# A change to a kernel

A Trainium2 kernel in raw Bass. Each change is traced through the code before it is run; then its result is given, and at the end why.

## The inputs

From the reference program:

~~~python
D_MODEL = 1024
BATCH = 1
SEQ = 1024
DEPTH = 1
MIX_WIDTH = D_MODEL
ATT_WIDTH = MIX_WIDTH // 2
RNN_WIDTH = MIX_WIDTH - ATT_WIDTH
N_ATT_HEADS = 4
ATT_HEAD_DIM = ATT_WIDTH // N_ATT_HEADS
QK_DIM = ATT_HEAD_DIM // 2
N_RNN_BLOCKS = 8
RNN_BLOCK = RNN_WIDTH // N_RNN_BLOCKS
CONV_WIDTH = 4
LRU_C = 8.0
N_GROUPS = 4
EXPERTS_PER_GROUP = 8
N_EXPERTS = N_GROUPS * EXPERTS_PER_GROUP
TOP_K = 2
EXPERT_FF = D_MODEL // 2
Q_BLOCK = 128
MOE_CHUNK = 128
NORM_EPS = 1e-6
HEAD_NORM_EPS = 1e-5
IN_COLS = 3 * ATT_WIDTH + 2 * RNN_WIDTH
kernel_name = 'hymba_diffattn_rglru_hiermoe'
_drawn_inputs = setup_inputs
def setup_inputs(seed: int = 0) -> dict:
    key = jax.random.key(seed)
    ks = jax.random.split(key, 24)
    f32 = jnp.float32
    nrm = lambda k, shape, scale: jax.random.normal(k, shape, f32) * scale
    u = jax.random.uniform(ks[12], (DEPTH, RNN_WIDTH), f32, 0.9, 0.999)
    sa = u ** (1.0 / LRU_C)
    return {
        'x': jax.random.normal(ks[0], (BATCH, SEQ, D_MODEL), f32),
        'mix_norm_w': 1.0 + nrm(ks[1], (DEPTH, D_MODEL), 0.02),
        'w_in': nrm(ks[2], (DEPTH, D_MODEL, IN_COLS), D_MODEL ** -0.5),
        'lambda_q1': nrm(ks[3], (DEPTH, QK_DIM), 0.1),
        'lambda_k1': nrm(ks[4], (DEPTH, QK_DIM), 0.1),
        'lambda_q2': nrm(ks[5], (DEPTH, QK_DIM), 0.1),
        'lambda_k2': nrm(ks[6], (DEPTH, QK_DIM), 0.1),
        'head_norm_w': 1.0 + nrm(ks[7], (DEPTH, ATT_HEAD_DIM), 0.02),
        'conv_w': nrm(ks[8], (DEPTH, CONV_WIDTH, RNN_WIDTH), CONV_WIDTH ** -0.5),
        'conv_b': nrm(ks[9], (DEPTH, RNN_WIDTH), 0.01),
        'w_rgate': nrm(ks[10], (DEPTH, N_RNN_BLOCKS, RNN_BLOCK, RNN_BLOCK), RNN_BLOCK ** -0.5),
        'b_rgate': nrm(ks[11], (DEPTH, RNN_WIDTH), 0.01),
        'w_igate': nrm(ks[13], (DEPTH, N_RNN_BLOCKS, RNN_BLOCK, RNN_BLOCK), RNN_BLOCK ** -0.5),
        'b_igate': nrm(ks[14], (DEPTH, RNN_WIDTH), 0.01),
        'lru_lambda': jnp.log(sa) - jnp.log1p(-sa),
        'w_out': nrm(ks[15], (DEPTH, MIX_WIDTH, D_MODEL), MIX_WIDTH ** -0.5),
        'ffn_norm_w': 1.0 + nrm(ks[16], (DEPTH, D_MODEL), 0.02),
        'w_router_group': nrm(ks[17], (DEPTH, D_MODEL, N_GROUPS), D_MODEL ** -0.5),
        'b_router_group': nrm(ks[18], (DEPTH, N_GROUPS), 0.01),
        'w_router_expert': nrm(ks[19], (DEPTH, D_MODEL, N_EXPERTS), D_MODEL ** -0.5),
        'b_router_expert': nrm(ks[20], (DEPTH, N_EXPERTS), 0.01),
        'w_exp_gate': nrm(ks[21], (DEPTH, N_EXPERTS, D_MODEL, EXPERT_FF), D_MODEL ** -0.5),
        'w_exp_up': nrm(ks[22], (DEPTH, N_EXPERTS, D_MODEL, EXPERT_FF), D_MODEL ** -0.5),
        'w_exp_down': nrm(ks[23], (DEPTH, N_EXPERTS, EXPERT_FF, D_MODEL), EXPERT_FF ** -0.5),
        'final_norm_w': 1.0 + nrm(jax.random.fold_in(key, 99), (D_MODEL,), 0.02),
    }
def setup_inputs(seed=0):
    import zlib
    import numpy as np
    out = dict(_drawn_inputs(seed))
    spreads = {}
    factors = {'lambda_q2': 35.024,
     'b_rgate': 35.199,
     'b_igate': 33.283,
     'b_router_group': 3.235,
     'b_router_expert': 4.45,
     'final_norm_w': 8.156}
    for name, (base, spread) in spreads.items():
        noise = np.random.default_rng([zlib.crc32(name.encode()), seed]).standard_normal(out[name].shape)
        drawn = base * np.exp(spread * noise) if base else spread * noise
        out[name] = __import__('jax').numpy.asarray(drawn.astype(out[name].dtype))
    for name, factor in factors.items():
        out[name] = (out[name] * factor).astype(out[name].dtype)
    return out
~~~

## The kernel

This version passes the check below. Parts that the changes do not touch are left out, as marked.

~~~python
from contextlib import ExitStack
import concourse.bass as bass
from concourse import mybir
P = 128
F32 = mybir.dt.float32
F32R = mybir.dt.float32r
I32 = mybir.dt.int32
U32 = mybir.dt.uint32
ALU = mybir.AluOpType
ACT = mybir.ActivationFunctionType
AX = mybir.AxisListType
SEQ = 1024
D = 1024
KT = D // P
TT = SEQ // P
HALF = 512
HEADS = 4
DH = 128
QK = 64
CT = 4
# ... lines 21 to 23 left out
NG = 4
# ... lines 25 to 28 left out
NX = SEQ * 2 // P - 1
# ... lines 30 to 34 left out
        self.eng, self.own = eng, own
# ... lines 36 to 41 left out
        self.sem, self.count = sem, 0
def span(start, n):
    return slice(start, start + n) if isinstance(start, int) else bass.ds(start, n)
def split_products(pe, out, lh, ll, rh, rl, start, stop):
    nc_mm = pe.matmul
    for o, h in zip(out, range(len(out))):
        nc_mm(o, lh, rh[h], start=start, stop=False)
    for o, h in zip(out, range(len(out))):
        nc_mm(o, lh, rl[h], start=False, stop=False)
    for o, h in zip(out, range(len(out))):
        last = nc_mm(o, ll, rh[h], start=False, stop=stop)
    return last
# ... lines 54 to 56 left out
    at = (f % 2) * HALF + (f // 2 + 1) * P
    return slice(at, at + P)
ROW_WIDTH = [(TT - s) * P for s in range(TT)]
def score_products(pe, ps_s, q_of, k_of, s):
    qt = slice((TT - 1 - s) * P, (TT - s) * P)
    for lo in range(0, ROW_WIDTH[s], HALF):
        cols = slice(lo, min(lo + HALF, ROW_WIDTH[s]))
        for n, (q_part, k_part) in enumerate(((0, 0), (0, 1), (1, 0))):
            for c in range(2):
                rows = slice(QK * c, QK * c + QK)
                mm = pe.matmul(ps_s[c][:, cols], q_of(q_part, rows, qt), k_of(k_part, rows, cols),
                               start=n == 0, stop=n == 2)
    return mm
def project_and_recur(nc, io, persist):
    mixT, qkvT, ident = persist["mixT"], persist["qkvT"], persist["ident"]
    with ExitStack() as ctx:
        sb = lambda name, shape, dt=F32: ctx.enter_context(nc.sbuf_tensor(name, shape, dt))
        sem = lambda name: ctx.enter_context(nc.semaphore(name))
# ... lines 75 to 79 left out
        q_parts, k_parts = persist["q_parts"], persist["k_parts"]
# ... lines 81 to 88 left out
        prob, ahead_raw, ahead_first = (persist[n] for n in ("prob", "ahead_raw", "ahead_first"))
# ... lines 90 to 93 left out
        rows = sb("rows", [32, P])
# ... lines 95 to 98 left out
        ps = [ctx.enter_context(nc.psum_tensor(f"ps_proj{n}", [P, 2, HALF], F32)) for n in range(2)]
        ps_t = [ctx.enter_context(nc.psum_tensor(f"ps_turn{n}", [P, 2, HALF], F32)) for n in range(2)]
# ... lines 101 to 287 left out
        def _(dve):
# ... lines 289 to 298 left out
            def low(i, c):
                dve.wait_ge(hi_out, i * 2 + (c + 1))
                at = span(i * 2 * P + c * P, P)
# ... lines 302 to 312 left out
            def convolve(t):
# ... lines 314 to 317 left out
                for back in (1, 2, 3):
                    at = t + 4 * (3 - back)
# ... lines 320 to 402 left out
            dve.tensor_tensor(ahead_first[1], ahead_raw, ahead_first[0].bitcast(F32), ALU.subtract).then_inc(low_here, 1)
        @block.tensor
        def _(pe):
# ... lines 406 to 415 left out
            def part(n, c, h, ks):
# ... lines 417 to 429 left out
            pe.transpose(ps_t[0][:, 0, 0:32], rows[:, :], ident[0:32, 0:32]).then_inc(chan_t, 1)
# ... lines 431 to 449 left out
            for c in range(2):
                part(c + 1, c, 1, range(KT)).then_inc(proj_done, 1)
# ... lines 452 to 455 left out
            for j in range(TT):
                out = ps[j % 2][:, (j // 2) % 2]
                pe.wait_ge(proj_out, 11 if j == 0 else max(12, 9 + j))
                for k in range(KT):
# ... lines 460 to 463 left out
                    mm = pe.matmul(out, hT_lo[:, k, tokens], wv_hi[:, :, k], start=False, stop=k == KT - 1)
                mm.then_inc(proj_done, 1)
                if FIRST_AT <= j < FIRST_AT + EARLY:
                    pe.wait_ge(first_split, 2)
                    pe.wait_ge(gates_read, CT + 1)
                    need(pe, first_read, 2 * (j - FIRST_AT))
                    score_products(pe, [bank[:, :, :].rearrange("p a n -> p (a n)") for bank in ps_t],
                                   lambda part, rows, cols: q_parts[rows, 0, part, cols],
                                   lambda part, rows, cols: k_parts[rows, 0, part, cols], j - FIRST_AT).then_inc(first_scores, 1)
AHEAD = 4 * (HEADS - 1)
def attend(nc, io, persist):
    mixT, qkvT, ident, head_ss = (persist[n] for n in ("mixT", "qkvT", "ident", "head_ss"))
    with ExitStack() as ctx:
        sb = lambda name, shape, dt=F32: ctx.enter_context(nc.sbuf_tensor(name, shape, dt))
        sem = lambda name: ctx.enter_context(nc.semaphore(name))
        q_parts, k_parts = persist["q_parts"], persist["k_parts"]
        v_nat = persist["v_nat"]
        hT_hi, hT_lo = persist["hT"]
        prob, ahead_raw, ahead_first = (persist[n] for n in ("prob", "ahead_raw", "ahead_first"))
        raw_here, high_here, low_here = (persist[n] for n in ("raw_here", "high_here", "low_here"))
        attT = qkvT[:, 6]
        ahead_w = nc.alloc_sbuf_tensor_at("ahead_w", [P, 2, 2, KT, P], F32R, offset=persist["raw_at"])
# ... lines 486 to 492 stand in the diff
        ps_o = ctx.enter_context(nc.psum_tensor("ps_o", [P, HALF], F32))
        ps_a = ctx.enter_context(nc.psum_tensor("ps_a", [P, HALF], F32))
        bias_ready = persist["bias_ready"]
        ahead_done = sem("ahead_done")
# ... lines 497 to 499 left out
        scores_read = sem("scores_read")
# ... lines 501 to 511 left out
        width = [(TT - s) * P for s in range(TT)]
# ... lines 513 to 519 left out
        def behind(h, s, k):
            head, e = (h, s - k) if s >= k else (h - 1, s - k + TT)
# ... lines 522 to 524 left out
        def part_of(parts, buffer, part, rows=slice(0, P), cols=slice(0, SEQ)):
            return parts[rows, span(buffer, 1), part, cols].rearrange("p o n -> p (o n)")
        def ahead_weight(f):
            return ahead_first if f == 0 else [ahead_w[:, f % 2, side] for side in range(2)]
        def ahead_home(g, part):
            parts = (q_parts, k_parts)[g // 2 % 2]
            return parts[:, (g // 4 + 1) % 2, part, g % 2 * HALF:(g % 2 + 1) * HALF]
# ... lines 532 to 537 stand in the diff
            for f in range(2, AHEAD // 2):
                sp.wait_ge(low_here, f)
# ... lines 540 to 546 stand in the diff
            for h in range(1, HEADS):
                pool.wait_ge(bias_ready, h)
                if h > 1:
# ... lines 550 to 555 stand in the diff
                step = h * TT + s
                if at := behind(h, s, 3):
                    n, head, e = at
                    act.wait_ge(pv_done, n + 1)
                    act.activation(mixT[:, head + 4, tile_of[e] * P:tile_of[e] * P + P], ps_o[:, 0:DH], ACT.Copy,
                                   scale=inv_sum[:, e, 0:1]).then_inc(out_scaled, 1)
                if at := behind(h, s, 2):
                    n, head, e = at
                    act.wait_ge(turned, n + 1)
                    need(act, pv_done, n)
                    act.activation(attT[:, 0:width[e]], ps_t[:, 0:width[e]], ACT.Copy).then_inc(turned_out, 1)
                if at := behind(h, s, 0):
                    n, head, e = at
                    for c in range(2):
                        act.wait_ge(scores_read, 2 * n + c + 3)
# ... lines 571 to 574 left out
                if (g := LAST_AT.get(step)) is not None:
                    act.wait_ge(ahead_done, g + 1)
                    need(act, scores_done, g // 4 * TT)
                    act.activation(ahead_home(g, 0), ps_a[:, :], ACT.Copy).then_inc(ahead_high, 1)
                if f := SPLIT_AT.get(step):
# ... lines 580 to 585 stand in the diff
                    need(act, out_squared, n - 1)
                    act.activation(junk[:, n % 2], mixT[:, head + 4, tile_of[e] * P:tile_of[e] * P + P], ACT.Square,
                                   accum_out=head_ss[:, span(head * TT + tile_of[e], 1)]).then_inc(out_squared, 1)
# ... lines 589 to 591 left out
        def _(dve):
            link = Link(dve, dve_own)
            dve.sem_inc(scores_read, 2 + 2 * EARLY)
            dve.sem_inc(att_ready, EARLY)
            def emit(h, s):
                step = h * TT + s
                if (g := LAST_AT.get(step - 1)) is not None:
                    dve.wait_ge(ahead_high, g + 1)
                    dve.tensor_tensor(ahead_home(g, 1), ps_a[:, :], ahead_home(g, 0).bitcast(F32),
                                      ALU.subtract).then_inc(ahead_out, 1)
                if at := behind(h, s, 0):
                    n, head, e = at
                    if s == 0:
                        dve.wait_ge(bias_ready, h + 1)
# ... lines 606 to 612 stand in the diff
                    dve.wait_ge(exp_done, n + 1)
                    link(dve.reciprocal(inv_sum[:, e, :], row_sum[:, e, :]))
                    link(dve.scalar_tensor_tensor(out=coef[:, e:e + 1], in0=row_sum[:, e, 0:1], scalar=lam[:, 5:6],
                                                  in1=inv_sum[:, e, 1:2], op0=ALU.mult, op1=ALU.mult))
                    dve.scalar_tensor_tensor(out=prob[:, n % 3, 0, 0:width[e]], in0=prob[:, n % 3, 1, 0:width[e]],
                                             scalar=coef[:, e:e + 1], in1=prob[:, n % 3, 0, 0:width[e]],
                                             op0=ALU.mult, op1=ALU.add).then_inc(att_ready, 1)
                if f := SPLIT_AT.get(step):
                    dve.wait_ge(high_here, f + 1)
                    dve.tensor_tensor(ahead_weight(f)[1], ahead_raw, ahead_weight(f)[0].bitcast(F32),
                                      ALU.subtract).then_inc(low_here, 1)
            pipeline(emit)
        @block.tensor
        def _(pe):
            pe.sem_inc(scores_done, EARLY)
            chunks = [(g, k) for g in range(AHEAD) for k in range(KT)]
            def scores(h, s):
                if s == 0:
# ... lines 631 to 637 stand in the diff
                high, low = ahead_weight(g // 2)
                if k == 0:
                    pe.wait_ge(low_here, g // 2 + 1)
                    need(pe, ahead_out, g)
                tokens = slice(g % 2 * HALF, (g % 2 + 1) * HALF)
                mm = split_products(pe, [ps_a[:, :]], high[:, k], low[:, k], [hT_hi[:, k, tokens]], [hT_lo[:, k, tokens]],
                                    k == 0, k == KT - 1)
                if k == KT - 1:
                    mm.then_inc(ahead_done, 1)
            def emit(h, s):
                if behind(h, s, 0):
                    scores(h, s)
                if at := behind(h, s, 3):
                    n, head, e = at
                    pe.wait_ge(turned_out, n + 1)
                    need(pe, out_scaled, n)
                    for k in range(TT - e):
                        mm = pe.matmul(ps_o[:, 0:DH], attT[:, k * P:(k + 1) * P],
                                       v_nat[:, k, head * DH:(head + 1) * DH],
                                       start=k == 0, stop=k == TT - e - 1)
                    mm.then_inc(pv_done, 1)
                if at := behind(h, s, 2):
                    n, head, e = at
                    pe.wait_ge(att_ready, n + 1)
                    need(pe, turned_out, n)
# ... lines 663 to 668 stand in the diff
def need(eng, sem, value):
    if not isinstance(value, int) or value > 0:
        eng.wait_ge(sem, value)
TILES = range(TT)
KB = 1024
def by_expert(cols):
# ... lines 675 to 677 left out
def mix_and_route(nc, io, persist, ctx):
    mixT, ident, head_ss, head_w = (persist[n] for n in ("mixT", "ident", "head_ss", "head_w"))
    entries, gates, extra, m = (persist[n] for n in ("entries", "gates", "extra", "main_sems"))
    hn_d, x2_d, qkvT = (persist[n] for n in ("hn_d", "x2_d", "qkvT"))
    sb = lambda name, shape, dt=F32: ctx.enter_context(nc.sbuf_tensor(name, shape, dt))
    sem = lambda name: ctx.enter_context(nc.semaphore(name))
# ... lines 684 to 728 left out
    persist["entry5"], persist["y_entry5"] = sb("entry5", [P, 2], I32), sb("y_entry5", [P, 2], I32)
    at = persist["moe_at"] = (nc.sbuf_base + 63) // 128 * 128 + 64
# ... lines 731 to 744 stand in the diff
    over = here("over", [P, NE, TT - 1], 113)
    before_wide = here("before_wide", [P, 2 * TT, NE], 100)
    before = here("before", [P, NX, NE], 102)
    persist["x5_sb"] = here("x5_sb", [P, 2, D], 104)
    ps_y = persist["ps"][0:2]
    ps_h = persist["ps"][2]
    ps_c, ps_r = (persist["ps"][3][:, a] for a in range(2))
    AT_LOGITS, AT_POS, AT_ENTRY = 0, 64, 128
    small_in = sem("small_in")
    x_in = [sem(f"x3_in{n}") for n in range(2)]
    x2_out = [sem(f"x2_out{n}") for n in range(2)]
    hn_out = [sem(f"hn_out{n}") for n in range(2)]
# ... lines 757 to 768 stand in the diff
    hn_ready = sem("hn_ready")
    x2_turned = sem("x2_turned")
# ... lines 771 to 790 left out
    k_order = [4, 5, 6, 7, 0, 1, 2, 3]
    def sync(sp):
# ... lines 793 to 805 left out
        for n in TILES:
            if n + 2 < TT:
                load_x(n + 2)
            if n == TT - 1:
                sp.wait_ge(c_split, 2 * TT)
                for half in range(2):
                    load_gate_up(sp, io, persist, m, expert_of(1), 1, half)
            sp.wait_ge(x2_ready, n + 1)
            sp.dma_start(x2_d[n * P:(n + 1) * P, :], x2_sb[:, n % 2]).then_inc(x2_out[n % 2], 16)
# ... lines 815 to 825 left out
    def gpsimd(pool):
# ... lines 827 to 834 left out
        pool.iota(entry[:, :, :], [[SEQ, 2], [P, TT]], base=1, channel_multiplier=1, **f).then_inc(set_up, 1)
# ... lines 836 to 842 left out
    def scalar(act):
        link = Link(act, act_own)
        def c_rnn(n):
            need(act, y_done, n - 1)
            act.activation(c_hi[:, n % 2, 4:8], mixT[:, 0:4, n * P:(n + 1) * P], ACT.Copy).then_inc(c_high, 1)
        def c_heads(n):
            act.wait_ge(c_turned, n + 1)
# ... lines 850 to 856 stand in the diff
            link(act.activation(hn_sb[:, n % 2], x2_sb[:, n % 2], ACT.Square, accum_out=stat[:, 0, n:n + 1]))
            act.activation(stat[:, 1, n:n + 1], stat[:, 0, n:n + 1], ACT.Sqrt, bias=eps[:, 1:2],
                           scale=1.0 / D).then_inc(root_ready, 1)
        def turned(n):
            act.wait_ge(x2_turned, n + 1)
# ... lines 862 to 880 stand in the diff
        turned(TT - 1)
    def gate_parts(act):
# ... lines 883 to 886 left out
    def vector(dve):
        link = Link(dve, dve_own)
        dve.wait_ge(persist["wout_in"], 32)
        link(dve.tensor_scalar(head_w[:, :], head_w[:, :], 1.0 - LAM_INIT, None, ALU.mult))
        def heads(n):
            need(dve, c_turned, n - 1)
            for h in range(HEADS):
                ins = dve.scalar_tensor_tensor(out=heads_n[:, n % 2, h * DH:(h + 1) * DH],
                                               in0=mixT[:, 4 + h, n * P:(n + 1) * P],
                                               scalar=head_r[:, h * TT + n:h * TT + n + 1], in1=head_w[:, :],
                                               op0=ALU.mult, op1=ALU.mult)
            ins.then_inc(heads_ready, 1)
        def rest_rnn(n):
            dve.wait_ge(c_high, n * 2 + 1)
# ... lines 901 to 914 stand in the diff
            dve.wait_ge(x_in[n % 2], n // 2 * 16 + 16)
            need(dve, x2_out[n % 2], n // 2 * 16)
            need(dve, x2_turned, n - 1)
            dve.tensor_tensor(x2_sb[:, n % 2], ps_y[n % 2][:, :, :].rearrange("p a n -> p (a n)"), x_sb[:, n % 2],
                              ALU.add).then_inc(x2_ready, 1)
# ... lines 920 to 963 left out
        def enter(n):
# ... lines 965 to 967 left out
                dve.sem_inc(entered, 1)
                return
# ... lines 970 to 985 stand in the diff
            dve.tensor_scalar(by_chunk(w_rt[:, k, NG:]), by_expert(w_rt_in[:, k, NG:]), norm_t[:, k:k + 1], None,
                              ALU.mult)
# ... lines 988 to 990 left out
        dve.wait_ge(set_up, 13)
        for n in range(TT + 1):
# ... lines 993 to 1000 stand in the diff
                if n > 1:
                    locate(n - 2)
                    enter(n - 2)
                if n + 1 < TT:
                    rest_rnn(n + 1)
                    rest_heads(n + 1)
# ... lines 1007 to 1037 left out
        dve.tensor_tensor(gates[:, 1, :], gates[:, 1, :], diff[:, 0, :], ALU.subtract).then_inc(gates_ready, 1)
# ... lines 1039 to 1076 left out
                                      op0=ALU.mult, op1=ALU.add))
        dve.tensor_copy(extra[:, 0:NX], slot_f[:, 0, 0:NX]).then_inc(extras_listed, 1)
    def tensor(pe):
# ... lines 1080 to 1096 stand in the diff
        def turn_x2(n):
            pe.wait_ge(x2_ready, n + 1)
            need(pe, x2T_ready, n)
            for k in range(KT):
                mm = pe.transpose(ps_h[:, k // 4, (k % 4) * P:(k % 4 + 1) * P], x2_sb[:, n % 2, k * P:(k + 1) * P], ident[:, :])
            mm.then_inc(x2_turned, 1)
        def router(n):
# ... lines 1104 to 1108 left out
            for k in range(KT):
                mm = pe.matmul(ps_r[:, AT_LOGITS:AT_LOGITS + NG + NE], x2T[:, n % 2, k], w_rt[:, k], start=k == 0, stop=k == KT - 1)
            mm.then_inc(routed, 1)
# ... lines 1112 to 1116 left out
            pe.matmul(ps_r[:, AT_POS:AT_POS + NE], earlier[:, :], both[:, :], start=False, stop=True).then_inc(counted, 1)
        def gather_entries(n):
            for w in range(2):
# ... lines 1120 to 1143 stand in the diff
        def idle_products(times):
            for _ in range(times):
                pe.matmul(ps_y[1][:, 1, 0:P], ident[:, :], ident[:, :], start=True, stop=True)
# ... lines 1147 to 1157 left out
    def overflow_products(pe):
        pe.wait_ge(placed, 2 * TT + 1)
        for n in range(2 * TT):
            mm = pe.matmul(ps_r[:, AT_ENTRY:AT_ENTRY + NX], at_extra[:, n], in_extra[:, n], start=n == 0, stop=n == 2 * TT - 1)
        mm.then_inc(found_sums, 1)
# ... lines 1163 to 1169 left out
    if isinstance(s, int) and s in (0, NE):
# ... lines 1171 to 1205 left out
def experts(nc, io, persist, ctx):
# ... lines 1207 to 1210 left out
    at = persist["moe_at"]
    here = lambda name, shape, kb, dt=F32: nc.alloc_sbuf_tensor_at(name, shape, dt, offset=at + kb * KB)
    sem = lambda name: ctx.enter_context(nc.semaphore(name))
# ... lines 1214 to 1238 left out
    def high(act, q, n, r, u, par):
        if n is not None:
            need(act, q.units_done, n - (RING - 1))
        act.activation(two(w_hi, r), raw_unit(u, par), ACT.Copy).then_inc(q.split_high, 1)
# ... lines 1243 to 1266 left out
    def turn_x(pe, q, par):
        for k in range(KT):
            mm = pe.transpose(ps_t[:, k // 4, (k % 4) * P:(k % 4 + 1) * P], x_sb[:, par, k * P:(k + 1) * P], ident[:, :])
        mm.then_inc(q.x_turned, 1)
    def turn_first(pe):
        for k in range(KT):
            mm = pe.transpose(ps_t[:, k // 4, (k % 4) * P:(k % 4 + 1) * P], x_sb[:, 0, k * P:(k + 1) * P], ident[:, :])
# ... lines 1274 to 1302 left out
    def turn_h(pe, q, n):
        pe.wait_ge(q.h_ready, n + 1)
        for f in range(FT):
            mm = pe.transpose(ps_t[:, 0, f * P:(f + 1) * P], h_sb[:, f * P:(f + 1) * P], ident[:, :])
# ... lines 1307 to 1321 left out
    AHEAD = 4
# ... lines 1323 to 1340 left out
    def load_steps(sp, emit):
        at = lambda s: expert_of(s) if s < NE else None
# ... lines 1343 to 1350 left out
        return (u if isinstance(s, int) and s in (0, NE) else u - FT) % RING
    def more_chunks(eng, body, after=None, ahead=None):
# ... lines 1353 to 1363 left out
    def sync(sp):
        def emit(s, half, par, down_of, gate_up_of):
            if has(s, -2):
                for part in range(2):
                    sp.wait_ge(m.split_low, unit_number(s, (part + 1) * KT // 2))
# ... lines 1369 to 1390 left out
    def gpsimd(pool):
        def step(n, par):
# ... lines 1393 to 1397 left out
        pool.indirect_dma_start(out=x_sb[:, 0], out_offset=None, in_=hn_rows,
                                in_offset=bass.IndirectOffsetOnAxis(ap=entries[:, 0:1], axis=0),
                                bounds_check=2 * SEQ - 1, oob_is_err=False).then_inc(m.x_in[0], 16)
# ... lines 1401 to 1408 left out
        for n in range(NE - 4, NE):
            pool.wait_ge(m.y_ready, n + 1)
            pool.indirect_dma_start(out=y_d, in_=y_sb[:, n % 2], in_offset=None,
                                    out_offset=bass.IndirectOffsetOnAxis(ap=entries[:, n:n + 1], axis=0),
                                    bounds_check=2 * SEQ - 1, oob_is_err=False).then_inc(m.y_out[n % 2], 16)
# ... lines 1414 to 1419 left out
    def scalar(act):
# ... lines 1421 to 1424 left out
        def emit(s, half, par):
            for u in range(UNITS):
                if u == x_unit(s) and has(s):
# ... lines 1428 to 1439 stand in the diff
                ending = isinstance(s, int) and s == NE
                if u == KT + 2 and ending:
# ... lines 1442 to 1461 left out
        def chunk(j):
            x_high(act, x, j, 0)
            for part in range(2):
                act.wait_ge(x.gu_in[0][part], j * 32 + 32)
# ... lines 1466 to 1572 left out
def combine(nc, io, persist, out, ctx):
    gates, stat, eps, at = (persist[n] for n in ("gates", "stat", "norm_eps", "moe_at"))
    x2_sb = x2_all(persist)
# ... lines 1576 to 1578 left out
    sem = lambda name: ctx.enter_context(nc.semaphore(name))
# ... lines 1580 to 1591 left out
    ident, ps = persist["ident"], persist["ps"]
# ... lines 1593 to 1615 left out
    def load_again(sp):
        sp.dma_start(x2_sb, persist["x2_d"].rearrange("(t p) n -> p t n", p=P)).then_inc(again_in, 16)
# ... lines 1618 to 1648 left out
    def sums(pe):
# ... lines 1650 to 1655 left out
        def weighed(t):
            pe.wait_ge(y_in[t], 32)
            for h in range(2):
                mm = pe.matmul(bank_of[t][:, h], gate_at[:, t // 2], y_second[:, t, h * HALF:(h + 1) * HALF],
                               start=False, stop=True)
            mm.then_inc(sums_done, 1)
# ... lines 1662 to 1686 left out
    def squares(act):
        link = Link(act, act_own)
        link(act.activation(stat[:, 1, 0:1], eps, ACT.Sqrt))
        for t in TILES:
            act.wait_ge(sums_done if t in bank_of else sum_ready, t // 2 + 1)
            link(act.activation(y_second[:, t], summed(t), ACT.Square, accum_out=stat[:, 0, t:t + 1]))
            act.activation(stat[:, 1, t:t + 1], stat[:, 0, t:t + 1], ACT.Sqrt, bias=eps,
                           scale=1.0 / D).then_inc(root_ready, 1)
    return dict(load_x2=load_x2, let_go=let_go, load_first=load_first, load_second=load_second, load_again=load_again, store=store, await_again=await_again, sums=sums,
                add_first=add_first, add_again=add_again, finish=finish, squares=squares)
def build(nc, io, out):
    with ExitStack() as ctx:
        persist = {
            "ident": ctx.enter_context(nc.sbuf_tensor("ident", [P, P], F32)),
        }
        persist["head_ss"] = ctx.enter_context(nc.sbuf_tensor("head_ss", [P, HEADS * TT], F32))
        persist["head_w"] = ctx.enter_context(nc.sbuf_tensor("head_w", [P, DH], F32))
        persist["gates"] = ctx.enter_context(nc.sbuf_tensor("gates", [P, 2, TT], F32))
# ... lines 1705 to 1708 left out
        persist["lam_loaded"] = ctx.enter_context(nc.semaphore("lam_loaded"))
        persist["bias_ready"] = ctx.enter_context(nc.semaphore("bias_ready"))
        persist["extra"] = ctx.enter_context(nc.sbuf_tensor("extra", [P, NX + 1], I32))
        persist["x2_d"] = nc.dram_tensor("x2_d", (SEQ, D), F32).ap()
        persist["hn_d"] = nc.dram_tensor("hn_d", (2, SEQ, D), F32).ap()
        persist["y_d"] = nc.dram_tensor("y_d", (2 * SEQ, D), F32).ap()
# ... lines 1715 to 1721 stand in the diff
        persist["v_nat"] = qkvT[:, 8:12].rearrange("p t n -> p (t n)").rearrange("p (k n) -> p k n", n=HALF)
        persist["prob"] = nc.alloc_sbuf_tensor_at("prob", [P, 3, 2, SEQ], F32, offset=nc.sbuf_base - 12 * SEQ * 4)
        persist["ahead_raw"] = qkvT[:, 7].rearrange("p (k n) -> p k n", n=P)
        for name in ("raw_here", "high_here", "low_here"):
            persist[name] = ctx.enter_context(nc.semaphore(name))
        mix_at = persist["mix_at"] = nc.sbuf_base
        persist["wout_at"] = mix_at + 76672
        with nc.sbuf_tensor("mixT", [P, 2 * CT, SEQ], F32) as mixT:
            persist["mixT"] = mixT
            parts_at = persist["parts_at"] = nc.sbuf_base
            with nc.sbuf_tensor("q_parts", [P, 2, 2, SEQ], F32R) as q_parts, \
                    nc.sbuf_tensor("k_parts", [P, 2, 2, SEQ], F32R) as k_parts:
                persist["q_parts"], persist["k_parts"] = q_parts, k_parts
                persist["ahead_first"] = [k_parts[:, 1, side].rearrange("p (k n) -> p k n", n=P) for side in range(2)]
                persist["scratch"] = [nc.alloc_sbuf_tensor_at(f"scratch{n}", [P, 2, SEQ], F32, offset=parts_at + n * 4 * SEQ * 4)
                                      for n in range(2)]
                project_and_recur(nc, io, persist)
                attend(nc, io, persist)
            gate_up_0 = qkvT[:, 0:KT].rearrange("p t n -> p (t n)").rearrange("p (w k n) -> p w k n", w=2, k=KT)
            gate_up_1 = nc.alloc_sbuf_tensor_at("gate_up_1", [P, 2, KT, FF], F32, offset=mix_at)
            with ExitStack() as moe:
                persist["ps"] = [moe.enter_context(nc.psum_tensor(f"ps_moe{n}", [P, 2, HALF], F32)) for n in range(4)]
                mixing = mix_and_route(nc, io, persist, moe)
                down_1 = nc.alloc_sbuf_tensor_at("down_1", [P, FT, D], F32, offset=persist["moe_at"] + 64 * KB)
                persist["gu_raw"], persist["d_raw"] = [gate_up_0, gate_up_1[:, :, :, :]], [qkvT[:, KT:KT + FT], down_1[:, :, :]]
                persist["tail"] = combine(nc, io, persist, out, moe)
                moving = experts(nc, io, persist, moe)
                block = moe.enter_context(nc.Block("moe"))
# ... lines 1750 to 1778 left out
    arrays, io = {}, {}
# ... lines 1780 to 1782 left out
        io[name] = nc.dram_tensor(f"in_{name}", a.shape, mybir.dt.from_np(a.dtype), kind="ExternalInput").ap()
# ... lines 1784 to 1787 left out
~~~

## The check

Each version is built for the chip and then run in the instruction-level simulator with its race detector on. The run must end, and the outputs must be finite and agree with the reference within bounds. A version can fail by a data race, a semaphore race, a deadlock, NaN or inf, wrong values, a read of memory that it has not written, or a refusal by the build. The simulator fills memory that was never written with NaN and refuses most reads of bytes that still belong to an earlier tile. The race detector takes semaphore waits and drains, with what follows from them, as order. Queue order serves between TensorE's matmuls and transposes, except in the row-tile case below; on another engine it does not order a compute instruction's write after an earlier compute instruction's read, whatever the distance. It also counts as data races, when nothing orders them, two engines on one PSUM bank and 32-partition quadrant, reads included; two matmuls from different row tiles of one tiling mode into one bank and quadrant; and two Pool instructions in which different Q7 cores both read or both write the same 16 partitions, the cores being counted from each operand's start partition. A wait on an engine's compute instruction covers its earlier compute instructions. Most reads of SBUF or PSUM bytes last written under another tensor's name are refused, padding included.

## Change 1, to the kernel above

~~~diff
--- before.py
+++ after.py
@@ -486,7 +486,14 @@
         bias_odd = nc.alloc_sbuf_tensor_at("bias_odd", [P, SEQ], F32, offset=persist["free_at"])
         junk = nc.alloc_sbuf_tensor_at("junk", [P, 2, DH], F32, offset=persist["free_at"] + SEQ * 4)
         bias = [persist["bias8"][:, :], bias_odd[:, :]]
+        moe_at = persist["wout_at"] - 32 * KB
         wout_raw = persist["wout_raw"] = nc.alloc_sbuf_tensor_at("wout_raw", [P, KT, D], F32, offset=persist["wout_at"])
+        wout_lo = persist["wout_lo"] = nc.alloc_sbuf_tensor_at("wout_lo", [P, KT, D], F32R, offset=persist["wout_at"])
+        rnn_hi = persist["rnn_hi"] = nc.alloc_sbuf_tensor_at("wout_rnn_hi", [P, CT, D], F32R, offset=moe_at + 64 * KB)
+        c_hi = persist["c_hi"] = nc.alloc_sbuf_tensor_at("c_hi", [P, 2, KT, P], F32R, offset=moe_at + 24 * KB)
+        c_lo = persist["c_lo"] = nc.alloc_sbuf_tensor_at("c_lo", [P, 2, KT, P], F32R, offset=moe_at + 92 * KB)
+        wout_rnn_in, wout_high, wout_split, c_high, c_split = (
+            persist[n] for n in ("wout_rnn_in", "wout_high", "wout_split", "c_high", "c_split"))
         neg_max, row_sum, inv_sum, coef, lam = (persist[n] for n in ("neg_max", "row_sum", "inv_sum", "coef", "lam"))
         ps_s = [ctx.enter_context(nc.psum_tensor(f"ps_s{c}", [P, SEQ], F32)) for c in range(2)]
         ps_t = ctx.enter_context(nc.psum_tensor("ps_t", [P, SEQ], F32))
@@ -532,6 +539,13 @@
         CHUNKS_AT = [0, 0] + [KT] * 4 + [KT // 2] * 16
         ends = [sum(CHUNKS_AT[:n + 1]) // KT - 1 if sum(CHUNKS_AT[:n + 1]) % KT == 0 else None for n in range(len(CHUNKS_AT))]
         LAST_AT = {n: g for n, g in enumerate(ends) if CHUNKS_AT[n]}
+        LAST = (HEADS - 1) * TT
+        WOUT_AT = {LAST + 3 + k: k for k in range(CT)}
+        MIX_AT = {**{LAST + 5 + k: (0, k) for k in range(CT)}, LAST + TT + 2: (1, 0)}
+        def score_banks(h, s):
+            if h == HEADS - 1 and s >= TT // 2:
+                return [ps_s[1][:, c * HALF:(c + 1) * HALF] for c in range(2)]
+            return [ps_s[c][:, :] for c in range(2)]
         SPLIT_AT = {2: 1, 4: 2, TT - 1: 3, TT + 4: 4, 2 * TT - 1: 5}
         @block.sync
         def _(sp):
@@ -540,7 +554,9 @@
                 sp.dma_start(ahead_raw, w_cols[:, :, ahead_cols(f)]).then_inc(raw_here, 16)
             sp.dma_start(persist["head_w"][:, :], io["head_norm_w"][0].partition_broadcast(P)).then_inc(persist["wout_in"], 16)
             sp.wait_ge(ahead_done, AHEAD)
-            sp.dma_start(wout_raw[:, :, :], io["w_out"][0].rearrange("(k p) n -> p k n", p=P)).then_inc(persist["wout_in"], 16)
+            w_rows = io["w_out"][0].rearrange("(k p) n -> p k n", p=P)
+            sp.dma_start(wout_raw[:, CT:], w_rows[:, CT:]).then_inc(wout_rnn_in, 16)
+            sp.dma_start(wout_raw[:, 0:CT], w_rows[:, 0:CT]).then_inc(persist["wout_in"], 16)
         @block.gpsimd
         def _(pool):
             pool.sem_clear(persist["project_sems"])
@@ -550,6 +566,14 @@
                     pool.wait_ge(scores_read, 2 * (h - 1) * TT + 2)
                 pool.tensor_scalar(bias[h % 2], bias[(h - 1) % 2], 2.0 ** (-8.0 / HEADS), 1.0,
                                    ALU.mult, ALU.mult).then_inc(bias_ready, 1)
+            for n in range(2):
+                pool.wait_ge(c_high, n + 1)
+                pool.tensor_tensor(c_lo[:, n, CT:], mixT[:, 0:CT, n * P:(n + 1) * P], c_hi[:, n, CT:].bitcast(F32),
+                                   ALU.subtract).then_inc(c_split, 1)
+            for k in range(CT):
+                pool.wait_ge(wout_high, k + 1)
+                pool.tensor_tensor(wout_lo[:, CT + k], wout_raw[:, CT + k], rnn_hi[:, k].bitcast(F32),
+                                   ALU.subtract).then_inc(wout_split, 1)
         @block.scalar
         def _(act):
             def emit(h, s):
@@ -580,6 +604,13 @@
                     act.wait_ge(raw_here, 16 * f + 16)
                     need(act, ahead_done, 2 * f - 2 if f > 2 else 0)
                     act.activation(ahead_weight(f)[0], ahead_raw, ACT.Copy).then_inc(high_here, 1)
+                if step in (LAST + 1, LAST + 2):
+                    n = step - LAST - 1
+                    act.wait_ge(ahead_done, AHEAD)
+                    act.activation(c_hi[:, n, CT:], mixT[:, 0:CT, n * P:(n + 1) * P], ACT.Copy).then_inc(c_high, 1)
+                if (k := WOUT_AT.get(step)) is not None:
+                    act.wait_ge(wout_rnn_in, 16)
+                    act.activation(rnn_hi[:, k], wout_raw[:, CT + k], ACT.Copy).then_inc(wout_high, 1)
                 if at := behind(h, s, 4):
                     n, head, e = at
                     act.wait_ge(out_scaled, n + 1)
@@ -606,7 +637,7 @@
                     dve.wait_ge(scores_done, n + 1)
                     b = bias[head % 2][:, SEQ - width[e]:SEQ]
                     for c in range(2):
-                        dve.tensor_tensor_reduce(prob[:, n % 3, c, 0:width[e]], ps_s[c][:, 0:width[e]], b, -(QK ** -0.5),
+                        dve.tensor_tensor_reduce(prob[:, n % 3, c, 0:width[e]], score_banks(head, e)[c][:, 0:width[e]], b, -(QK ** -0.5),
                                                  3e38, ALU.add, ALU.min, neg_max[:, e, c:c + 1]).then_inc(scores_read, 1)
                 if at := behind(h, s, 1):
                     n, head, e = at
@@ -631,7 +662,7 @@
                     pe.wait_ge(ahead_out, 4 * h)
                 pe.wait_ge(scores_read, 2 * (h * TT + s) + 2)
                 own = h % 2
-                mm = score_products(pe, ps_s, lambda part, rows, cols: part_of(q_parts, own, part, rows, cols),
+                mm = score_products(pe, score_banks(h, s), lambda part, rows, cols: part_of(q_parts, own, part, rows, cols),
                                     lambda part, rows, cols: part_of(k_parts, own, part, rows, cols), s)
                 mm.then_inc(scores_done, 1)
             def project_ahead(g, k):
@@ -663,6 +694,16 @@
                     for k in range(TT - e):
                         mm = pe.transpose(ps_t[:, k * P:(k + 1) * P], prob[:, n % 3, 0, k * P:(k + 1) * P], ident[:, :])
                     mm.then_inc(turned, 1)
+                if (at := MIX_AT.get(h * TT + s)) is not None:
+                    n, k = at
+                    if n:
+                        pe.wait_ge(scores_read, 2 * HEADS * TT + 2)
+                    pe.wait_ge(c_split, n + 1)
+                    pe.wait_ge(wout_split, k + 1)
+                    split_products(pe, [ps_s[n][:, g * HALF:(g + 1) * HALF] for g in range(2)],
+                                   c_hi[:, n, CT + k], c_lo[:, n, CT + k],
+                                   [rnn_hi[:, k, g * HALF:(g + 1) * HALF] for g in range(2)],
+                                   [wout_lo[:, CT + k, g * HALF:(g + 1) * HALF] for g in range(2)], k == 0, False)
                 for _ in range(CHUNKS_AT[h * TT + s] if h * TT + s < len(CHUNKS_AT) else 0):
                     project_ahead(*chunks.pop(0))
             pipeline(emit)
@@ -731,14 +772,13 @@
     here = lambda name, shape, kb, dt=F32: nc.alloc_sbuf_tensor_at(name, shape, dt, offset=at + kb * KB)
     wout_raw, hn_sb = persist["wout_raw"], qkvT[:, KT:KT + 2]
     x2T = qkvT[:, KT + 2:KT + 4].rearrange("p b (k n) -> p b k n", n=P)
-    wout_hi = here("wout_hi", [P, KT, D], 0, F32R)
+    heads_hi, rnn_hi = here("wout_heads_hi", [P, CT, D], 0, F32R), persist["rnn_hi"]
+    wout_hi = lambda k: heads_hi[:, k] if k < CT else rnn_hi[:, k - CT]
     assert at + 32 * KB == persist["wout_at"]
-    wout_lo = here("wout_lo", [P, KT, D], 32, F32R)
-    c_hi = here("c_hi", [P, 2, KT, P], 64, F32R)
-    c_lo = here("c_lo", [P, 2, KT, P], 72, F32R)
+    wout_lo, c_hi, c_lo = (persist[n] for n in ("wout_lo", "c_hi", "c_lo"))
     heads_n = here("heads_n", [P, 2, HEADS * DH], 80)
     x_sb = here("x_sb", [P, 2, D], 84)
-    x2_sb = here("x2_sb", [P, 2, D], 92)
+    x2_sb = here("x2_sb", [P, 2, D], 16)
     norm_w = here("ffn_w", [P, D], 100)
     at_place = here("at_place", [P, 2, P], 112)
     at_extra = here("at_extra", [P, 2 * TT, P], 48)
@@ -757,12 +797,9 @@
     persist["x2_out"], persist["hn_out"] = x2_out, hn_out
     set_up = sem("set_up3")
     head_root = sem("head_root")
-    wout_high = sem("wout_high")
-    wout_split = sem("wout_split")
+    wout_high, wout_split, c_high, c_split = (persist[n] for n in ("wout_high", "wout_split", "c_high", "c_split"))
     heads_ready = sem("heads_ready")
     c_turned = sem("c_turned")
-    c_high = sem("c_high")
-    c_split = sem("c_split")
     y_done = sem("y_done")
     x2_ready = sem("x2_ready")
     root_ready = sem("root3_ready")
@@ -850,7 +887,7 @@
             act.activation(c_hi[:, n % 2, 0:4], ps_c.rearrange("p (k n) -> p k n", n=P), ACT.Copy).then_inc(c_high, 1)
         def w_high(ks):
             for k in ks:
-                act.activation(wout_hi[:, k], wout_raw[:, k], ACT.Copy).then_inc(wout_high, 1)
+                act.activation(wout_hi(k), wout_raw[:, k], ACT.Copy).then_inc(wout_high, 1)
         def norm(n):
             act.wait_ge(x2_ready, n + 1)
             need(act, hn_out[n % 2], n // 2 * 32)
@@ -862,19 +899,19 @@
             need(act, routed, n - 1)
             act.activation(x2T[:, n % 2], ps_h[:, :, :].rearrange("p a (k n) -> p (a k) n", n=P),
                            ACT.Copy).then_inc(x2T_ready, 1)
-        c_rnn(0)
-        act.wait_ge(persist["wout_in"], 32)
-        w_high(k_order[0:1])
         act.wait_ge(set_up, 2)
         act.activation(head_r[:, :], head_ss[:, :], ACT.Sqrt, bias=eps[:, 0:1], scale=1.0 / DH).then_inc(head_root, 1)
-        w_high(k_order[1:3])
+        act.wait_ge(persist["wout_in"], 32)
+        w_high(range(0, 2))
         c_heads(0)
-        w_high(k_order[3:])
+        w_high(range(2, 3))
+        c_heads(1)
+        w_high(range(3, CT))
         for n in TILES:
             if n:
                 norm(n - 1)
                 turned(n - 1)
-            if n + 1 < TT:
+            if 0 < n < TT - 1:
                 c_rnn(n + 1)
                 c_heads(n + 1)
         norm(TT - 1)
@@ -901,14 +938,14 @@
             dve.tensor_tensor(c_lo[:, n % 2, 4:8], mixT[:, 0:4, n * P:(n + 1) * P],
                               c_hi[:, n % 2, 4:8].bitcast(F32), ALU.subtract).then_inc(c_split, 1)
         def rest_heads(n):
-            dve.wait_ge(c_high, n * 2 + 2)
+            dve.wait_ge(c_high, n + 3 if n < 2 else n * 2 + 2)
             dve.tensor_tensor(c_lo[:, n % 2, 0:4], ps_c.rearrange("p (k n) -> p k n", n=P),
                               c_hi[:, n % 2, 0:4].bitcast(F32), ALU.subtract).then_inc(c_split, 1)
         def w_low(js):
             for j in js:
                 k = k_order[j]
                 dve.wait_ge(wout_high, j + 1)
-                dve.tensor_tensor(wout_lo[:, k], wout_raw[:, k], wout_hi[:, k].bitcast(F32),
+                dve.tensor_tensor(wout_lo[:, k], wout_raw[:, k], wout_hi(k).bitcast(F32),
                                   ALU.subtract).then_inc(wout_split, 1)
         def residual(n):
             dve.wait_ge(y_done, n + 1)
@@ -970,16 +1007,16 @@
             link(dve.tensor_scalar(empty[:, :], found[:, :], 0.0, 4.0 * SEQ, ALU.is_equal, ALU.mult))
             dve.scalar_tensor_tensor(out=entries[:, 0:NE], in0=found[:, :], scalar=-1.0, in1=empty[:, :],
                                      op0=ALU.add, op1=ALU.add).then_inc(entered, 1)
-        rest_rnn(0)
-        w_low(range(0, 1))
         dve.wait_ge(head_root, 1)
         link(dve.reciprocal(head_r[:, :], head_r[:, :]))
         heads(0)
-        w_low(range(1, 3))
+        heads(1)
+        w_low(range(CT, CT + 1))
         rest_heads(0)
-        w_low(range(3, 5))
-        heads(1)
-        w_low(range(5, KT))
+        w_low(range(CT + 1, CT + 2))
+        w_low(range(CT + 2, CT + 3))
+        rest_heads(1)
+        w_low(range(CT + 3, KT))
         dve.wait_ge(small_in, 96)
         for k in range(KT):
             dve.tensor_scalar(w_rt[:, k, 0:NG], w_rt_in[:, k, 0:NG], norm_t[:, k:k + 1], None, ALU.mult)
@@ -993,8 +1030,6 @@
             if n:
                 residual(n - 1)
             if n == 0:
-                rest_rnn(1)
-                rest_heads(1)
                 heads(2)
             elif n < TT:
                 normed(n - 1)
@@ -1080,17 +1115,17 @@
         def mix(n, js):
             for j in js:
                 k = k_order[j]
-                if n == 0:
+                if n == 0 or (n == 1 and j < CT):
                     pe.wait_ge(wout_split, j + 1)
                 mm = split_products(pe, [ps_y[n % 2][:, h] for h in range(2)],
                                     c_hi[:, n % 2, k], c_lo[:, n % 2, k],
-                                    [wout_hi[:, k, h * HALF:(h + 1) * HALF] for h in range(2)],
+                                    [wout_hi(k)[:, h * HALF:(h + 1) * HALF] for h in range(2)],
                                     [wout_lo[:, k, h * HALF:(h + 1) * HALF] for h in range(2)],
                                     j == 0, j == KT - 1)
             return mm
         def turn_heads(n):
             pe.wait_ge(heads_ready, n + 1)
-            need(pe, c_split, 2 * n)
+            need(pe, c_split, 2 * n + 1 if n == 1 else 2 * n)
             for h in range(HEADS):
                 mm = pe.transpose(ps_c[:, h * DH:(h + 1) * DH], heads_n[:, n % 2, h * DH:(h + 1) * DH], ident[:, :])
             mm.then_inc(c_turned, 1)
@@ -1120,24 +1155,33 @@
                 pe.wait_ge(placed, 2 * n + w + 1)
                 mm = pe.matmul(ps_r[:, AT_ENTRY:AT_ENTRY + NE], at_place[:, w], chunk_has[:, w], start=w == 0, stop=w == 1)
             mm.then_inc(found_sums, 1)
+        mix(1, range(1, 3))
+        turn_heads(0)
+        mix(1, range(3, 4))
         for n in TILES:
-            pe.wait_ge(c_split, 2 * n + 1)
-            need(pe, x2_ready, n - 1)
-            mix(n, range(0, 1))
+            if n > 1:
+                pe.wait_ge(c_split, 2 * n + 1)
+                need(pe, x2_ready, n - 1)
+                mix(n, range(0, 2))
             if n == 0:
-                turn_heads(0)
-            mix(n, range(1, 2))
+                pe.wait_ge(c_split, 3)
+                mix(0, range(4, 5))
             if n:
                 turn_x2(n - 1)
             if n > 1:
                 rank(n - 2)
-            mix(n, range(2, 4))
-            if n + 1 < TT:
+                mix(n, range(2, 4))
+            if n == 0:
+                turn_heads(1)
+            elif n + 1 < TT:
                 turn_heads(n + 1)
             if n > 1:
                 gather_entries(n - 2)
-            pe.wait_ge(c_split, 2 * n + 2)
-            mix(n, range(4, 5))
+                pe.wait_ge(c_split, 2 * n + 2)
+                mix(n, range(4, 5))
+            if n == 1:
+                pe.wait_ge(c_split, 4)
+                mix(1, range(4, 5))
             if n:
                 router(n - 1)
             mix(n, range(5, KT)).then_inc(y_done, 1)
@@ -1428,12 +1472,11 @@
                     if isinstance(s, int) and s == 0:
                         persist["gate_parts"](act)
                         first_high(act)
+                        for n in range(2):
+                            act.wait_ge(persist["x2_out"][n], 16 * (TT // 2))
                     else:
                         x_high(act, m, s, par)
                 if u == silu_unit(s) and has(s, 1):
-                    if isinstance(s, int) and s == 1:
-                        for n in range(2):
-                            act.wait_ge(persist["x2_out"][n], 16 * (TT // 2))
                     act.wait_ge(m.units_done, unit_number(s - 1, KT))
                     need(act, m.h_ready, s - 1)
                     silu(act, m, 1 - par)
@@ -1715,7 +1758,8 @@
         persist["entries"] = ctx.enter_context(nc.sbuf_tensor("entries", [P, CHUNKS], I32))
         persist["act_own"] = Own(ctx.enter_context(nc.semaphore("act_own")))
         persist["dve_own"] = Own(ctx.enter_context(nc.semaphore("dve_own")))
-        persist["wout_in"] = ctx.enter_context(nc.semaphore("wout_in"))
+        for name in ("wout_in", "wout_rnn_in", "wout_high", "wout_split", "c_high", "c_split"):
+            persist[name] = ctx.enter_context(nc.semaphore(name))
         persist["main_sems"] = StepSems(lambda name: ctx.enter_context(nc.semaphore(name)), "main", 2)
         qkvT = ctx.enter_context(nc.sbuf_tensor("qkvT", [P, 12, SEQ], F32))
         persist["qkvT"] = qkvT
~~~

### Trace

1. Hunks in order.
- `attend` setup: `wout_lo`, `rnn_hi`, `c_hi`, `c_lo` placed at fixed offsets; five semaphores taken from `persist`.
- Tables `WOUT_AT`, `MIX_AT`; `score_banks` for the last head.
- Sync: the `w_out` load becomes two DMAs, on `wout_rnn_in` and `wout_in`.
- Pool: two `c_lo` subtractions, four `wout_lo` subtractions.
- ACT: `c_hi` at LAST+1 and LAST+2, `rnn_hi` from LAST+3.
- DVE and PE scores use `score_banks`; PE adds early mixing products.
- `mix_and_route`: `heads_hi` at 0, `x2_sb` moved to 16 KiB, semaphores shared.
- ACT, DVE and PE prologues and loops reordered; counts changed.
- `experts`: the `x2_out` wait moves to the first x unit.
- `build`: persistent semaphores.

2. Addresses, relative to `mix_at`: `moe_at` = 76672 − 32768 = 43904.
- `mixT` is 0..32768, `q_parts` ..49152, `k_parts` ..65536.
- `c_hi` is 68480..76672, `wout_raw` and `wout_lo` 76672..109440, `rnn_hi` 109440..125824, `c_lo` 138112..146304.
- The four new regions miss `mixT` and the parts.
- `free_at`, `raw_at` and the place of `hT` are left out. The printed lines do not show whether `bias_odd` or `junk` meets `c_hi` or `c_lo`. Against the ahead work, `act.wait_ge(ahead_done, AHEAD)` stands before the first `c_hi` write, and Pool follows through `c_high`.

3. Does that wait finish in time? `CHUNKS_AT` sums to 0+0+32+64 = 96 = 12·8, ending at step 21. LAST is 24, so `ahead_done` reaches 12 before step 25. The DMA to `wout_rnn_in` waits for the same count. No cycle.

4. Are scores safe in `ps_s[1]`? For head 3 and s = 4, the width is 512, one bank per half. The two c groups come from row tiles 0 and 64 and keep separate banks. PE waits `scores_read` ≥ 2·28+2 = 58; DVE starts with 2 in addition to the early count and reads of row 27 bring it to 58. So row tile 0 enters the bank last used by row tile 64 only after DVE has read it. At s = 7 the width is 128 and the same holds. DVE uses the same helper.

5. Do the early products collide with scores? `(0,0)` runs at step 29 into `ps_s[0]`, whose last score row was 27, read before row 28 was issued. `(1,0)` runs at step 34 into `ps_s[1]` after `scores_read` ≥ 66; row 31 gives 2·31+4 = 66. Steps reach 35 because the k = 4 stage of row 31 is there. The start flag is set once per bank: `k == 0`, first product only.

6. Pool chain: `c_lo[:, n, CT:]` is [P,4,128], as are the `mixT` slice and `c_hi`. All operands are in SBUF. `wout_lo[:, CT+k]` is written over `wout_raw[:, CT+k]` at matching elements after `wout_high` ≥ k+1; ACT has read it by then. PE waits `wout_split` ≥ k+1 and `c_split` ≥ n+1. ACT emits `rnn_hi[k]` at 27+k and PE needs it at 29+k. Pool's bias writes for head 3 precede, needing `scores_read` 34 only. No loop of waits.

7. Does the accumulation survive the change of name? `ps_s0` and `ps_s1` take banks 0..3, as do `ps_moe0` and `ps_moe1`, in allocation order. No printed write into them lies between, and `mix(1, …)` has start only at `j == 0`. The Trainium skill's PSUM page says the bits belong to physical PSUM, so later products add to the partial sum. The later products write every element of both banks under the new name before DVE reads them. Whether the accumulate itself counts as a read under the old name is not shown.

8. Counts in the second phase. `c_high` and `c_split` enter at 2, `wout_high` and `wout_split` at 4.
- `c_heads(0)` gives `c_high` 3 and `c_heads(1)` gives 4; `rest_heads` waits n+3. For n = 2, `rest_rnn` waits 5 and `rest_heads` 6, matching ACT.
- PE: `turn_heads(1)` needs `c_split` 3, the reading of `ps_c` by `rest_heads(0)`. `turn_heads(2)` needs 4. For n = 7 the wait is 14.
- Sync waits `c_split` 16 before loading over `mixT`; totals are still 2·8.

9. Deadlock in the prologue? ACT: k 0 and 1, `c_heads(0)`, k 2, `c_heads(1)`, k 3. DVE: `heads(0)`, `heads(1)`, low 4, `rest_heads(0)`, low 5 and 6, `rest_heads(1)`, low 7. PE: tile 1 j 1..3 around `turn_heads(0)`, then j 4 of tile 0 (`wout_split` 5), `turn_heads(1)`, then the rest. `c_heads(1)` needs `turn_heads(1)`, which needs low 4 and `rest_heads(0)`, both available after `c_heads(0)`. It closes.

10. Is every product made once? Tile 0: 0..3 early, 4, 5..7. Tile 1: 0 early, 1..3, 4, 5..7. Tiles 2..7: 0..1, 2..3, 4, 5..7. `idle_products` would clear `ps_y[1]`, but its definition follows the loop, so its calls cannot precede. Tile 2 overwrites `c_hi[:, 0]` only after `need(act, y_done, 1)`.

11. Moved buffers. `x2_sb` at 16..24 KiB lies after `heads_hi` 0..16 and before `c_hi` 24..32. `c_lo` at 92..100 follows `x_sb` 84..92. `down_1` covers `rnn_hi` where the old `c_hi` and `c_lo` stood, all last read by the last mix; its load gate is left out. The experts' use of 16..24 KiB must follow `x2_out`: the wait now comes after `first_high`. The else branch is `x_high`, so `first_high` splits x rather than a weight unit; its placement, and any unit emitted before it, is left out.

12. `wout_in` still totals 32: `head_w` and the heads half. `head_w` is read after 32. The rnn half is on its own semaphore. The shared semaphores are allocated outside `project_sems`.

13. Weighing: no printed line gives a fault. The riskiest accesses are the accumulation carried across the phases, closed by the physical written-bits and identical banks, and `c_hi` at 68480 beside unprinted buffers. The forecast is a pass, with the unseen placements as the remaining doubt.

Verdict before the run: it passes the check (chance of passing: 72 in 100).

### Result

The version read memory that it had not written, or went out of bounds.

~~~text
RuntimeError: Attempt to read data for psum tensor ps_moe1 (id: 11) accessed memory that's potentially conflicting with
  - ps_s1 (line 498, 
~~~

## Trying a fix

The message, cut after "line 498,", refuses a read of `ps_moe1` over bytes written as `ps_s1`; 498 is the `ps_s` allocation. Step 7 left this open. `MIX_AT` sends (1, 0) into `ps_s[1]`; the next phase then issues `mix(1, range(1, 3))`, with start false, into `ps_y[1]`, which is `ps_moe1`. Accumulating reads the old sums. No printed DVE read comes first: `residual(0)` reads `ps_moe0`. Tile 0 carries sums from `ps_s0` to `ps_moe0` the same way. The carried banks need one tensor name through both phases. `ps_proj` and `ps_turn` fill all eight banks, so allocating the pair in `build` and lending it to projection, scores and mixing keeps the layout and nests every lifetime.

~~~diff
--- before.py
+++ after.py
@@ -97,5 +97,5 @@
         stat = sb("stat", [P, 3, TT])
         eps = sb("eps", [P, 1])
-        ps = [ctx.enter_context(nc.psum_tensor(f"ps_proj{n}", [P, 2, HALF], F32)) for n in range(2)]
+        ps = persist["ps"]
         ps_t = [ctx.enter_context(nc.psum_tensor(f"ps_turn{n}", [P, 2, HALF], F32)) for n in range(2)]
         junk, xn_sb, norm_w = tmp[0:2], tmp[2:4], tmp[4]
@@ -496,5 +496,5 @@
             persist[n] for n in ("wout_rnn_in", "wout_high", "wout_split", "c_high", "c_split"))
         neg_max, row_sum, inv_sum, coef, lam = (persist[n] for n in ("neg_max", "row_sum", "inv_sum", "coef", "lam"))
-        ps_s = [ctx.enter_context(nc.psum_tensor(f"ps_s{c}", [P, SEQ], F32)) for c in range(2)]
+        ps_s = [bank[:, :, :].rearrange("p a n -> p (a n)") for bank in persist["ps"]]
         ps_t = ctx.enter_context(nc.psum_tensor("ps_t", [P, SEQ], F32))
         ps_o = ctx.enter_context(nc.psum_tensor("ps_o", [P, HALF], F32))
@@ -1764,4 +1764,5 @@
         qkvT = ctx.enter_context(nc.sbuf_tensor("qkvT", [P, 12, SEQ], F32))
         persist["qkvT"] = qkvT
+        persist["ps"] = [ctx.enter_context(nc.psum_tensor(f"ps_moe{n}", [P, 2, HALF], F32)) for n in range(2)]
         persist["v_nat"] = qkvT[:, 8:12].rearrange("p t n -> p (t n)").rearrange("p (k n) -> p k n", n=HALF)
         persist["prob"] = nc.alloc_sbuf_tensor_at("prob", [P, 3, 2, SEQ], F32, offset=nc.sbuf_base - 12 * SEQ * 4)
@@ -1785,5 +1786,5 @@
             gate_up_1 = nc.alloc_sbuf_tensor_at("gate_up_1", [P, 2, KT, FF], F32, offset=mix_at)
             with ExitStack() as moe:
-                persist["ps"] = [moe.enter_context(nc.psum_tensor(f"ps_moe{n}", [P, 2, HALF], F32)) for n in range(4)]
+                persist["ps"] = persist["ps"] + [moe.enter_context(nc.psum_tensor(f"ps_moe{n}", [P, 2, HALF], F32)) for n in range(2, 4)]
                 mixing = mix_and_route(nc, io, persist, moe)
                 down_1 = nc.alloc_sbuf_tensor_at("down_1", [P, FT, D], F32, offset=persist["moe_at"] + 64 * KB)
~~~

Early and late products now share the names `ps_moe0` and `ps_moe1`, so neither accumulation crosses a name. Each phase still totals eight banks: 4 + 4, 4 + 2 + 1 + 1, and 4 + 4. The flattened views accept the same slices as the old score tensors. No wait changes. The remaining doubt is a later fault hidden until now, most likely in the moved `x2_sb` or in the experts' unprinted buffers; a pass is more likely than not. Chance of passing: 77 in 100.

The patched version passed the check.

The run confirms that one name through both phases clears the refusal, and that the check finds no second fault behind it; the patched version was not run on a chip. If both old names had the same banks, the patch only quiets the check: every product and wait is unchanged. It keeps the change's overlap. It gives up the name guard on the first pair between phases: stale projection sums or scores there are no longer refused.

## Why change 1 failed

The deciding rule is the check's: most reads of bytes last written under another tensor's name are refused, and a matmul with `start` false counts as one where the written-bits are set. Before the change every mixing group opened in `mix` itself, at `j == 0`, so its later additions met bytes of the same name.

Only the checker objects if both names share the banks: the Trainium skill's PSUM page says the written-bits belong to physical PSUM, so tensors aliasing a bank share them. The failing version was not run on a chip.

The trace in hindsight. Step 7 went wrong. It reached the place, then wrote "Whether the accumulate itself counts as a read under the old name is not shown" and left it. The check states its refusal of reads across names, and the PSUM page says a matmul without `first_mm` accumulates where the bit is set, so its result depends on the old bytes. That was enough to forecast the refusal. Step 7's other argument, that later products write every element under the new name before DVE reads, covers DVE only; the first of those products already needs the old bytes. Step 13 then offered "the physical written-bits and identical banks" as the closing reason, which speaks for the chip and not for this check. Its "no printed line gives a fault" is false: the printed `start` flags and tensor names give this one.

Step 5's order for `(1,0)` holds. Step 11 takes the `else` branch to settle that `first_high` splits x; its body is left out, so that stays an inference, although the patched version passed with that order.

To carry over. When an accumulation group is opened in one phase and continued in another, check that every matmul with start false adds to bytes last written under the name of the PSUM tensor that it targets, as most other reads must; equal banks do not satisfy this simulator.
